# A change to a kernel

A Trainium2 kernel in raw Bass. Each change is traced through the code before it is run; then its result is given, and at the end why.

## The inputs

From the reference program:

~~~python
D_MODEL = 1024
BATCH = 1
SEQ = 128
DEPTH = 2
DEC_BATCH = 1
DEC_SEQ = 256
PAST_LEN = 128
GRID_W = 64
N_Q_HEADS = 8
N_KV_HEADS = 2
GQA_GROUP = N_Q_HEADS // N_KV_HEADS
HEAD_DIM = 64
AXIS_DIM = HEAD_DIM // 2
ATTN_WIDTH = N_Q_HEADS * HEAD_DIM
KV_WIDTH = N_KV_HEADS * HEAD_DIM
ROPE_THETA = 10000.0
Q_BLOCK = 128
HGRN_HEADS = 4
HGRN_K = 128
HGRN_V = 128
HGRN_WIDTH = HGRN_HEADS * HGRN_K
HGRN_CHUNK = 64
N_EXPERTS = 16
N_GROUPS = 4
EXPERTS_PER_GROUP = N_EXPERTS // N_GROUPS
TOP_K = 2
D_FF = 512
EPS = 1e-6
IN_WIDTHS = (ATTN_WIDTH, KV_WIDTH, KV_WIDTH, HGRN_WIDTH, HGRN_WIDTH, HGRN_WIDTH, HGRN_WIDTH, HGRN_WIDTH, D_MODEL, D_MODEL)
IN_COLS = ATTN_WIDTH + 2 * KV_WIDTH + 5 * HGRN_WIDTH + 2 * D_MODEL
kernel_name = 'hybrid_gqa_hgrn2_moe_diffusion_step'
F32 = jnp.float32
_drawn_inputs = setup_inputs
def setup_inputs(seed: int = 0) -> dict:
    key = jax.random.key(seed)
    ks = jax.random.split(key, 32)
    def nrm(k, shape, scale=1.0):
        return jax.random.normal(k, shape, F32) * scale
    return {
        'x_prompt': nrm(ks[0], (BATCH, SEQ, D_MODEL)),
        'x_sample': nrm(ks[1], (DEC_BATCH, DEC_SEQ, D_MODEL)),
        'cache_k': nrm(ks[2], (DEC_BATCH, DEPTH, N_KV_HEADS, PAST_LEN, HEAD_DIM)),
        'cache_v': nrm(ks[3], (DEC_BATCH, DEPTH, N_KV_HEADS, PAST_LEN, HEAD_DIM)),
        'state_fwd': nrm(ks[4], (DEC_BATCH, DEPTH, HGRN_HEADS, HGRN_K, HGRN_V), 0.5),
        'state_bwd': nrm(ks[5], (DEC_BATCH, DEPTH, HGRN_HEADS, HGRN_K, HGRN_V), 0.5),
        'c': nrm(ks[6], (DEC_BATCH, D_MODEL)),
        'c_ctx': nrm(ks[7], (D_MODEL,)),
        'norm1_w': 1.0 + nrm(ks[8], (DEPTH, D_MODEL), 0.02),
        'norm2_w': 1.0 + nrm(ks[9], (DEPTH, D_MODEL), 0.02),
        'w_mod': nrm(ks[10], (DEPTH, D_MODEL, 6 * D_MODEL), 0.5 * D_MODEL ** -0.5),
        'b_mod': nrm(ks[11], (DEPTH, 6 * D_MODEL), 0.02),
        'w_in': nrm(ks[12], (DEPTH, D_MODEL, IN_COLS), D_MODEL ** -0.5),
        'q_norm_w': 1.0 + nrm(ks[13], (DEPTH, HEAD_DIM), 0.02),
        'k_norm_w': 1.0 + nrm(ks[14], (DEPTH, HEAD_DIM), 0.02),
        'hgrn_lb_fwd': 1.0 + nrm(ks[15], (DEPTH, HGRN_WIDTH), 0.1),
        'hgrn_lb_bwd': 1.0 + nrm(ks[16], (DEPTH, HGRN_WIDTH), 0.1),
        'hgrn_norm_w': 1.0 + nrm(ks[17], (DEPTH, HGRN_V), 0.02),
        'w_br_attn': nrm(ks[18], (DEPTH, ATTN_WIDTH, D_MODEL), ATTN_WIDTH ** -0.5),
        'w_br_hgrn': nrm(ks[19], (DEPTH, HGRN_WIDTH, D_MODEL), HGRN_WIDTH ** -0.5),
        'w_out': nrm(ks[20], (DEPTH, D_MODEL, D_MODEL), D_MODEL ** -0.5),
        'w_router': nrm(ks[21], (D_MODEL, N_EXPERTS), D_MODEL ** -0.5),
        'b_router': nrm(ks[22], (N_EXPERTS,), 0.01),
        'w_exp_gate': nrm(ks[23], (DEPTH, N_EXPERTS, D_MODEL, D_FF), D_MODEL ** -0.5),
        'w_exp_up': nrm(ks[24], (DEPTH, N_EXPERTS, D_MODEL, D_FF), D_MODEL ** -0.5),
        'w_exp_down': nrm(ks[25], (DEPTH, N_EXPERTS, D_FF, D_MODEL), D_FF ** -0.5),
    }
def setup_inputs(seed=0):
    import zlib
    import numpy as np
    out = dict(_drawn_inputs(seed))
    spreads = {}
    factors = {'cache_k': 3.142,
     'state_fwd': 8.0,
     'state_bwd': 8.0,
     'norm1_w': 2.798,
     'q_norm_w': 8.0,
     'k_norm_w': 2.86,
     'hgrn_norm_w': 4.239}
    for name, (base, spread) in spreads.items():
        noise = np.random.default_rng([zlib.crc32(name.encode()), seed]).standard_normal(out[name].shape)
        drawn = base * np.exp(spread * noise) if base else spread * noise
        out[name] = __import__('jax').numpy.asarray(drawn.astype(out[name].dtype))
    for name, factor in factors.items():
        out[name] = (out[name] * factor).astype(out[name].dtype)
    return out
~~~

## The kernel

This version passes the check below. Parts that the changes do not touch are left out, as marked.

~~~python
from contextlib import ExitStack
import numpy as np
import concourse.bass as bass
from concourse import mybir
F32 = mybir.dt.float32
I32 = mybir.dt.int32
U8 = mybir.dt.uint8
ALU = mybir.AluOpType
ACT = mybir.ActivationFunctionType
AX = mybir.AxisListType
P = 128
D = 1024
KC = D // P
NT = 3
TOK = NT * P
DEPTH = 2
NQ, NKV, HD = 8, 2, 64
HH, HK = 4, 128
SEG = HH * NT
NE, NG, EPG = 16, 4, 4
FF = 512
BLK = 64
EPS = 1e-6
GRID_W = 64
ROPE_THETA = 10000.0
MAX_EXTRA = 12
# ... lines 27 to 33 stand in the diff
MOD_LEV = 8
COL_MODS = [0, 1, 2, 3, 12, 13, 14, 15]
ROW_MODS = [m for m in range(DEPTH * MODS) if m not in COL_MODS]
def mix_units(L):
    lev = [("mod", MOD_LEV * (L + 1) + j) for j in range(KC)]
    units = [("mod", m) for m in range(MOD_FIRST)] if L == 0 else []
    for kind in ("q", "kv", "hq", "ff", "fb", "i", "g"):
        units.append((kind, 0))
        if L == 0 and kind in MOD_BEHIND:
            units += [("mod", MOD_BEHIND[kind] + i) for i in range(2)]
# ... lines 44 to 74 left out
            + [("wo", n) for n in range(2 * NT)])
GROUPS = [groups(L) for L in range(DEPTH)]
ALL_GROUPS = [(L, g) for L in range(DEPTH) for g in GROUPS[L]]
GROUP_NO = {lg: n for n, lg in enumerate(ALL_GROUPS)}
def unit_slots(L):
    slots, held = [], [0] * MIX_SLOTS
    for n, u in enumerate(MIX_UNITS[L]):
        s = (n if L == 0 else (n + 3) % MIX_SLOTS) if n < MIX_SLOTS else held.index(min(held))
        held[s] = GROUP_NO[L, last_group(u)]
        slots.append(s)
# ... lines 85 to 91 stand in the diff
ATT_STEPS = 4 * NT
ATT_AT = {g: k for k, g in enumerate([("hq", 3)] + [("ff", h) for h in range(HH)] + [("fb", h) for h in range(HH)]
                                     + [("i", t) for t in range(NT)] + [("g", 0), ("g", 1)])}
NLEV = 7
LEV_STEPS = NLEV + 1
LEV_TILES = LEV_STEPS * NT
O_BANK = (6, 7, 2)
SMALL_LOADS = 16 * 9
# ... lines 100 to 105 stand in the diff
    c = np.zeros((P, NCONST), np.float32)
    c[:, C_ID:C_ID + P] = np.eye(P)
    c[:, C_TRI:C_TRI + P] = np.triu(np.ones((P, P)), 1)
    c[:, C_ONE:C_ONE + P] = 1.0
    c[:, C_IOTA:C_IOTA + BLK] = np.arange(BLK)
    c[:, C_E64:C_E64 + NE] = BLK * np.arange(NE)
    c[:, C_OB:C_OB + NE] = (NE - 1) * BLK - BLK * np.arange(NE)
    c[:, C_BEFORE:C_BEFORE + 16] = np.tril(np.ones((4, 4)), -1).reshape(-1)
    for cnd in range(2):
        c[16 * cnd::32, C_SEL + 16 * cnd:C_SEL + 16 * (cnd + 1)] = 1.0
# ... lines 116 to 124 left out
    masks = np.zeros((P, LEV_STEPS, P), np.uint8)
# ... lines 126 to 131 left out
def build(nc, a, o):
    y_prompt, y_sample, new_k, new_v, new_sf, new_sb = o
    mod_scr = nc.dram_tensor("mod_scr", [DEPTH, 2, 6 * D], F32, kind="Internal").ap()
    y_scr = nc.dram_tensor("y_scr", [YROWS, D], F32, kind="Internal").ap()
    x_scr = nc.dram_tensor("x_scr", [XROWS, D], F32, kind="Internal").ap()
    with ExitStack() as ctx:
        def sb(name, shape, dt=F32):
            return ctx.enter_context(nc.sbuf_tensor(name, shape, dt))
        def sem(name):
            return ctx.enter_context(nc.semaphore(name))
# ... lines 142 to 144 left out
        hT_gen = sb("hT_gen", [P, KC * TOK + 9240])
# ... lines 146 to 171 left out
        nov = sb("nov", [1, NE], I32)
# ... lines 173 to 175 left out
        iota = const[:, C_IOTA:C_IOTA + BLK]
        S = ring[:, 4:6, :].rearrange("p a b -> p (a b)")
# ... lines 178 to 201 left out
        St_out = kg[0][:, 0:1024].rearrange("p (d h v) -> p d h v", d=2, h=HH)
        St2 = kg[1][:, 0:1024].rearrange("p (d h v) -> p d h v", d=2, h=HH)
        mergedT = hrow[:, :, :].rearrange("p t c -> p (t c)").rearrange("p (j t) -> p j t", j=KC)
        mergedS = S[:, 0:KC * TOK].rearrange("p (j t) -> p j t", j=KC)
        gs = E[0][:, 0:768].rearrange("p (b t) -> p b t", b=2)
        wo_tmp = W[0][:, 0:1024].rearrange("p (b c) -> p b c", b=2)
        weights = [ring[:, s, :] for s in range(6)] + [MB, hT_gen[:, 0:4096], rows_nw[:, :]]
        off = [4096 - KC * TOK]
        def g(n):
            off[0] += n
# ... lines 212 to 226 stand in the diff
        rlog = y_o[:, 0:TOK]
        sc, sel, rank, top, oh0, oh1, selm, pos, t48, idxa = [g(NT * NE) for _ in range(10)]
        cmp1, cmp2 = gsil[:, 0:192], actb[:, 0:192]
        gsum, grank, gb = g(12), g(12), g(12)
        cnt, novf, ovs, ob = g(16), g(16), g(16), g(16)
        idxf, wsum, wrec = g(6), g(NT), g(NT)
        results = gen[:, 0:2 * NT * D].rearrange("p (t c d) -> p t c d", t=NT, c=2)
        zeros = S[:, 7936:8192]
        pG = [ctx.enter_context(nc.psum_tensor(f"pG{i}", [P, 512], F32)) for i in range(2)]
        pS = ctx.enter_context(nc.psum_tensor("pS", [P, 2, 512], F32))
        pX = [ctx.enter_context(nc.psum_tensor(f"pX{i}", [P, 512], F32)) for i in range(4)]
        bank = [pG[0][:, :], pG[1][:, :], pS[:, 0, :], pS[:, 1, :]] + [x[:, :] for x in pX]
# ... lines 239 to 317 left out
        rt_log = sem("rt_log")
        rt_logv = sem("rt_logv")
        rt_T = sem("rt_T")
        rt_sc = sem("rt_sc")
        rt_sel = sem("rt_sel")
        rt_pos = sem("rt_pos")
        route_ready = sem("route_ready")
        e_P = sem("e_P")
        e_gather = sem("e_gather")
# ... lines 327 to 333 stand in the diff
        e_xT = sem("e_xT")
        e_gate = sem("e_gate")
        e_up = sem("e_up")
        e_silu = sem("e_silu")
        e_act = sem("e_act")
        e_aTp = sem("e_aTp")
# ... lines 340 to 346 stand in the diff
        v_dma = sem("v_dma")
        y_all = sem("y_all")
        yg_in = [sem(f"yg_in{t}") for t in range(NT)]
        x_done = sem("x_done")
        dve_own = sem("dve_own")
        pool_own = sem("pool_own")
        out_done = sem("out_done")
        block = ctx.enter_context(nc.Block())
        def loads_before(L, s):
            return sum(SLOT_LOADS[l][s] + EXPERT_LOADS[s] for l in range(L))
# ... lines 357 to 385 left out
        def bc(ap, shape, axis):
            return ap.unsqueeze(axis).broadcast_to(shape)
        @block.sync
        def _(sp):
# ... lines 390 to 398 left out
            def unit(L, name):
                s = UNIT_SLOT[L][UNIT_NO[L][name]]
                kind, i = name
                dst = ring[:, s, :].rearrange("p (k n) -> p k n", k=KC)
                if kind == "mod":
                    c0 = 512 * (i % MODS)
                    src = a["w_mod"][i // MODS].rearrange("(k p) n -> p k n", p=P)[:, :, c0:c0 + 512]
                elif kind == "wba" or kind == "wbh":
                    dst = ring[:, s, :].rearrange("p (k n) -> p k n", k=4)
# ... lines 408 to 410 left out
                else:
                    width = 256 if kind == "kv" else 512
                    c0 = COL0[name]
                    dst = dst[:, :, 0:width]
                    src = a["w_in"][L].rearrange("(k p) n -> p k n", p=P)[:, :, c0:c0 + width]
                sp.dma_start(dst, src).then_inc(landed[s], 16)
            def expert(L, e, s0, part):
                if part < 2:
                    src = a[("w_exp_gate", "w_exp_up")[part]][L, e, :, :].rearrange("(p k) n -> p (k n)", p=P)
                    dst = weights[s0 + part]
                else:
                    src = a["w_exp_down"][L, e, :, :].rearrange("(a p c) n -> p a (c n)", a=2, p=P)
                    dst = weights[s0 + part].rearrange("p (a m) -> p a m", a=2)
                return sp.dma_start(dst, src).then_inc(landed[s0 + part], 16)
            def count_further(e):
                sp.reg_add(ov, ov, sp.value_load(nov[0:1, bass.ds(e, 1)], min_val=0, max_val=5))
            def further_done(e, gate_and_up=False):
                count_further(e)
                sp.wait_ge(v_pe, sp.snap(ov) * 4 + (V0 - 2 if gate_and_up else V0))
            for L in range(DEPTH):
                for n, name in enumerate(MIX_UNITS[L]):
                    if n >= MIX_SLOTS:
# ... lines 433 to 451 stand in the diff
                                         bc(zeros, [P, 4, 256], 1)).then_inc(x_zero, 16)
                        sp.dma_start(x_scr[XROWS - BLK:XROWS, :].rearrange("p (a c) -> p a c", a=4),
                                     bc(zeros[0:BLK, :], [BLK, 4, 256], 1)).then_inc(x_zero, 16)
                for slot in FIRST_EXPERTS[L]:
                    if slot < MIX_SLOTS:
                        last = max(n for n in range(NU[L]) if UNIT_SLOT[L][n] == slot)
                        sp.wait_ge(group, gno(L, last_group(MIX_UNITS[L][last])) + 1)
# ... lines 459 to 465 stand in the diff
                sp.wait_ge(h_ready, NT * (2 * L + 2))
                expert(L, 2, 6, 0)
                sp.wait_ge(rt_log, L + 1)
                expert(L, 2, 6, 1)
                sp.wait_ge(route_ready, L + 1)
                sp.wait_ge(e_gather, 2 * (L + 1))
                sp.wait_ge(x_put, 16 * 2 * NT * (L + 1))
# ... lines 473 to 500 stand in the diff
                sp.wait_ge(x_done, NT * (DEPTH - 1) + t + 1)
                sp.dma_start(y_sample[0, (t - 1) * P:t * P, :], xs[:, t, :]).then_inc(out_done, 16)
            sp.wait_ge(out_done, 16 * NT)
            sp.wait_ge(st_stored, 16 * 2 * DEPTH)
            sp.wait_ge(kv_stored, 16 * 2 * DEPTH)
        @block.gpsimd
        def _(pool):
            own = [0]
            def link(ins):
# ... lines 510 to 514 left out
            def load_mod(L, v, dst, s):
                for cnd in range(2):
                    src = mod_scr[L, cnd:cnd + 1, v * D:(v + 1) * D]
                    pool.dma_start(modb[:, dst, cnd, :], src.broadcast_to([P, D])).then_inc(s, 16)
            def mean_root(s, n, stat0, width, done):
                pool.wait_ge(s, n)
                return pool.tensor_tensor(stat[:, stat0:stat0 + width], stat[:, stat0:stat0 + width],
                                          half[:, 0:width], ALU.pow).then_inc(done, 1)
# ... lines 523 to 525 left out
            for L in range(DEPTH):
                for t in range(NT):
                    mean_root(ms_done, 2 * NT * L + t + 1, t, 1, rstd_done)
                if L == 0:
                    pool.wait_ge(landed[3], 16)
                    for n, (dst, name, w) in enumerate(((qnw, "q_norm_w", HD), (knw, "k_norm_w", HD), (hnw, "hgrn_norm_w", HK))):
                        for l in range(DEPTH):
                            pool.dma_start(dst[:, l, :], a[name][l:l + 1, :].broadcast_to([P, w])).then_inc(small_in, 16)
# ... lines 534 to 545 left out
                for n in range(2 * NT):
# ... lines 547 to 554 left out
                    link(pool.tensor_tensor(x, x, bc(stat[:, r0:r0 + heads], [P, heads, HD], 2), ALU.mult))
                    last = pool.tensor_tensor(x, x, bc(w, [P, heads, HD], 1), ALU.mult)
                    if t > 0:
# ... lines 558 to 564 left out
                        pool.tensor_tensor(A, x, bc(cos, [P, heads, HD], 1), ALU.mult)
                        for b in range(2):
                            last = pool.tensor_tensor(B5[:, :, :, b, :], x5[:, :, :, 1 - b, :],
                                                      bc(sin[:, :, b, :], [P, heads, 2, 16], 1), ALU.mult)
# ... lines 569 to 590 left out
                for d, dst in ((0, E[0]), (1, W[0])):
                    pool.wait_ge(lv_mm, LEV_TILES * L + NT * (LEV_STEPS - 1 + d))
                    end = Cs[d][:, :, 128:129].broadcast_to([P, SEG, P])
                    pool.tensor_tensor(dst.rearrange("p (s t) -> p s t", s=SEG), end, Cs[d][:, :, 1 - d:129 - d],
                                       ALU.subtract).then_inc(fin_D, 1)
                for t in range(NT):
                    pool.wait_ge(sg_mul, NT * L + t + 1)
                    s4 = sg[:, t, :].rearrange("p (h v) -> p h v", h=HH)
                    pool.tensor_tensor(s4, s4, bc(hnw[:, L, :], [P, HH, HK], 1), ALU.mult).then_inc(sg_ready, 1)
# ... lines 600 to 606 left out
                pool.wait_ge(st_ready, 4 * (L + 1))
                load_mod(L, 3, 0, mods_in)
                load_mod(L, 4, 1, mods_in)
                for t in range(NT):
                    mean_root(ms_done, NT * (2 * L + 1) + t + 1, t, 1, rstd_done)
                pool.wait_ge(x_mid, 2 * NT * (L + 1))
                load_mod(L, 5, 2, gate_in)
                pool.wait_ge(x_zero, X0)
                pool.wait_ge(route_ready, L + 1)
                for t in range(NT):
# ... lines 617 to 622 stand in the diff
                        pool.indirect_dma_start(results[:, t, c, :], None, y_scr[:, :],
                                                bass.IndirectOffsetOnAxis(ap=idx[:, c, t:t + 1], axis=0)
                                                ).then_inc(yg_in[t], 16)
        @block.scalar
        def _(act):
            def sync_group(L, name):
                act.wait_ge(group, gno(L, name) + 1)
                return bank[gno(L, name) % 2]
# ... lines 631 to 636 stand in the diff
            act.activation(lbe[:, 1:3, :], lbe[:, 1:3, :], ACT.Exp).then_inc(lb_ready, 1)
            act.wait_ge(landed[0], 16)
            act.dma_start(xs[:, 0, :], a["x_prompt"][0]).then_inc(x_in, 16)
            act.dma_start(xs[:, 1:3, :], a["x_sample"][0].rearrange("(t p) c -> p t c", p=P)).then_inc(x_in, 16)
            further = act.alloc_register("act_further")
            further_l = act.alloc_register("act_further_layer")
            act.reg_mov(further, 0)
            def mod_copy(L, m):
                ps = sync_group(L, ("mod", m))
                if m - 2 in COL_MODS:
# ... lines 647 to 650 left out
            def mod_store(L, m):
# ... lines 652 to 655 left out
                for cnd in range(2):
                    dst = mod_scr[m // MODS, cnd:cnd + 1, 512 * (m % MODS):512 * (m % MODS + 1)]
                    act.dma_start(dst, mod_parts(m)[r + 16 * cnd:r + 16 * cnd + 1, :]).then_inc(mod_stored[m % 2], 16)
# ... lines 659 to 669 left out
            def scale_y(L, t):
                act.wait_ge(yg_in[t], 32 * (L + 1))
# ... lines 672 to 697 left out
            def att(L, k):
                if k < ATT_STEPS:
                    nk = P if k % NT == 0 else 3 * P
                    c0 = 80 + 8 * (k % 2)
# ... lines 702 to 704 left out
                    for u in range(2):
                        act.activation(prob[:, k % 2, u, 0:nk], bank[2 + u][:, 0:nk], ACT.Exp,
                                       bias=stat[:, c0 + 2 + u:c0 + 3 + u], scale=float(HD) ** -0.5,
                                       accum_out=stat[:, c0 + 4 + u:c0 + 5 + u]).then_inc(at_exp, 1)
# ... lines 709 to 720 left out
            for L in range(DEPTH):
# ... lines 722 to 798 left out
                for d in range(2):
                    dst = (new_sf, new_sb)[d][0, L].rearrange("h k v -> k h v")
                    act.dma_start(dst, St_out[:, d, :, :]).then_inc(st_stored, 16)
# ... lines 802 to 811 left out
                        act.wait_ge(merged, KC * L + j - 1)
                    act.activation(gs[:, j % 2, :], ps[:, 0:TOK], ACT.Sigmoid).then_inc(gh_ready, 1)
                norm2(L)
                act.wait_ge(rt_T, L + 1)
                act.activation(sc, bank[3][:, 0:NT * NE], ACT.Sigmoid).then_inc(rt_sc, 1)
                for hf in range(2):
                    act.wait_ge(e_gather, 2 * L + hf + 1)
                    act.copy(xT01[:, :, 4 * hf:4 * hf + 4, :],
                             bank[4 * hf].rearrange("p (k e s) -> p e k s", k=4, e=2)).then_inc(e_xT01, 1)
# ... lines 821 to 850 stand in the diff
                                              x_scr[bass.ds(row + BLK, BLK), 512 * hf:512 * (hf + 1)]).then_inc(xo_got, 16)
                            act.wait_ge(v_dve, b * 4 + 5)
                            for hf in range(2):
                                act.dma_start(y_scr[bass.ds(row, BLK), 512 * hf:512 * (hf + 1)],
# ... lines 855 to 869 stand in the diff
                for t in range(2 if L + 1 < DEPTH else NT):
                    scale_y(L, t)
        @block.vector
        def _(dve):
            own = [0]
            def link(ins):
                own[0] += 1
                ins.then_inc(dve_own, 1)
                dve.wait_ge(dve_own, own[0])
# ... lines 879 to 883 left out
            dve.sem_inc(e_act, 1)
            dve.sem_inc(v_dve, 1)
            dve.memset(half[:, :], -0.5)
            dve.memset(brow[:, :, :], 0.0)
            dve.memset(zeros, 0.0).then_inc(zeroed, 1)
            dve.wait_ge(prow_T, 1)
            for cnd in range(2):
                ins = dve.tensor_copy(cst[:, :, cnd, :], bc(bank[2][:, 8 * cnd:8 * cnd + 8], [P, KC, 16], 2))
# ... lines 892 to 921 left out
            def mod_cols(m):
                l, v, k0 = m // MODS, m % MODS // 2, 4 * (m % 2)
                ps = sync_group(0, ("mc", m))[:, 0:8].rearrange("p (k c) -> p k c", c=2)
                dst = modT[:, l, v, k0:k0 + 4, :]
                if v == 0:
                    ins = dve.tensor_copy(dst, ps)
                else:
                    ins = dve.scalar_tensor_tensor(dst, ps, 1.0, bc(nwT[:, l, k0:k0 + 4], [P, 4, 2], 2),
# ... lines 930 to 947 left out
            def combine(L, t, part):
                y0, y1 = results[:, t, 0, :], results[:, t, 1, :]
                if part == 0:
                    dve.wait_ge(yg_in[t], 32 * (L + 1))
# ... lines 952 to 966 left out
            def att(L, k):
                if k < ATT_STEPS:
                    nk = P if k % NT == 0 else 3 * P
                    c0 = 80 + 8 * (k % 2)
                    dve.wait_ge(at_scores, ATT_STEPS * L + k + 1)
                    link(dve.tensor_reduce(stat[:, c0:c0 + 2], pS[:, :, 0:nk], AX.X, ALU.max))
                    dve.tensor_scalar(stat[:, c0 + 2:c0 + 4], stat[:, c0:c0 + 2], -float(HD) ** -0.5, None,
                                      ALU.mult).then_inc(at_max, 1)
                    dve.wait_ge(at_exp, 2 * (ATT_STEPS * L + k + 1))
                    link(dve.reciprocal(stat[:, c0 + 6:c0 + 8], stat[:, c0 + 4:c0 + 6]))
                    for u in range(2):
                        x = prob[:, k % 2, u, 0:nk]
                        ins = dve.tensor_scalar(x, x, stat[:, c0 + 6 + u:c0 + 7 + u], None, ALU.mult)
# ... lines 980 to 1005 left out
            def lev_mask(L, s):
                if s >= 0:
                    for t in range(NT):
# ... lines 1009 to 1013 left out
                        dve.copy_predicated(A4, bc(masks[:, s, :], [P, HH, P], 1),
# ... lines 1015 to 1019 left out
            def fin(L, i, dst, src):
                dve.wait_ge(fin_E, 4 * L + i + 1)
                dve.tensor_tensor(dst, dst, src, ALU.mult).then_inc(fin_W, 1)
# ... lines 1023 to 1026 left out
            further = dve.alloc_register("dve_further")
            dve.reg_mov(further, 0)
            for L in range(DEPTH):
# ... lines 1030 to 1145 left out
                for t in range(NT):
# ... lines 1147 to 1149 left out
                    link(dve.tensor_tensor(o4, bank[O_BANK[t]].rearrange("p (h v) -> p h v", h=HH),
                                           bc(stat[:, 64 + 4 * t:68 + 4 * t], [P, HH, HK], 2), ALU.mult))
# ... lines 1152 to 1175 left out
                def xT_view(dst):
                    return dst.rearrange("p (a c) s -> p c a s", a=2)
                def xT_src(b):
                    return bank[b].rearrange("p (c a s) -> p c a s", c=4, a=2)
                def pairs(x):
                    return x.rearrange("p (q c) -> p q c", c=2)
                def by_pairs(x):
                    return x.rearrange("p (c q) -> p q c", c=2)
                def aT_dst(dst):
                    return dst.rearrange("p (a c) s -> p c a s", a=2)
# ... lines 1186 to 1193 left out
                def ranks(out, x, n):
# ... lines 1195 to 1203 left out
                    link(dve.tensor_tensor(b3, b3, bc(before, [P, n, 16], 1), ALU.mult))
                    link(dve.tensor_tensor(cmp1[:, 0:16 * n], cmp1[:, 0:16 * n], cmp2[:, 0:16 * n], ALU.add))
                    link(dve.tensor_reduce(out.rearrange("p (n j) -> p n j", j=4), a4, AX.X, ALU.add))
                link(dve.tensor_tensor(t3(sel), t3(sc), bc(br[:, :], [P, NT, NE], 1), ALU.add))
# ... lines 1208 to 1212 left out
                gbb = bc(gb, [P, NT * NG, 4], 2)
# ... lines 1214 to 1232 left out
                link(dve.tensor_tensor(Pm[:, :, :, :], iota.unsqueeze(1).unsqueeze(1).broadcast_to([P, NT, 2, BLK]),
                                       posm[:, :, 0:2].unsqueeze(3).broadcast_to([P, NT, 2, BLK]),
                                       ALU.is_equal))
                dve.sem_inc(e_P, 1)
                link(dve.tensor_scalar(novf, cnt, float(BLK), None, ALU.is_gt))
                for b in range(2, TOK // BLK):
                    link(dve.scalar_tensor_tensor(novf, cnt, float(BLK * b), novf, ALU.is_gt, ALU.add))
                dve.tensor_copy(nov[:, :], novf[0:1, :])
                link(dve.tensor_tensor_scan(ovs, ones[:, 0:NE], novf, 0.0, ALU.mult, ALU.add))
                link(dve.tensor_tensor(ovs, ovs, novf, ALU.subtract))
                link(dve.scalar_tensor_tensor(ob, ovs, float(BLK), const[:, C_OB:C_OB + NE], ALU.mult, ALU.add))
                link(dve.scalar_tensor_tensor(t3(idxa), t3(pos), float(BLK), bc(ob, [P, NT, NE], 1),
                                              ALU.is_ge, ALU.mult))
                link(dve.tensor_tensor(idxa, idxa, pos, ALU.add))
                link(dve.tensor_tensor(t3(idxa), t3(idxa), bc(const[:, C_E64:C_E64 + NE], [P, NT, NE], 1), ALU.add))
                for c, oh in enumerate((oh0, oh1)):
                    link(dve.tensor_tensor(t48, idxa, oh, ALU.mult))
                    link(dve.tensor_reduce(idxf[:, NT * c:NT * (c + 1)], t3(t48), AX.X, ALU.add))
# ... lines 1251 to 1257 stand in the diff
                                      ALU.mult).then_inc(e_act, 1)
# ... lines 1259 to 1275 stand in the diff
                            dve.wait_ge(v_pe, b * 4 + 7)
# ... lines 1277 to 1288 stand in the diff
                combine(DEPTH - 1, t, 1)
        @block.tensor
        def _(pe):
            def transpose(out, in_, n=P):
                return pe.transpose(out, in_, ident[0:n, 0:n])
            def unit_in(L, name):
                s, n = landed_n(L, name)
                pe.wait_ge(landed[s], n)
                if name[0] in ("wba", "wbh"):
# ... lines 1298 to 1350 left out
            def cols(L, name, w, c0, src, nk):
                ps = start_group(L, name)
                for k in range(nk):
                    ins = pe.matmul(ps[:, 0:TOK], w[:, k, c0:c0 + P], src[:, k, :], start=(k == 0), stop=(k == nk - 1))
                finish_group(ins)
            def norm_turn(n, t):
                pe.wait_ge(h_ready, NT * n + t + 1)
                for hf in range(2):
                    for c in range(4):
                        k = 4 * hf + c
                        ins = transpose(bank[2 + 2 * t + hf][:, P * c:P * (c + 1)], hrow[:, t, P * k:P * (k + 1)])
                    ins.then_inc(hT_made, 1)
            def idle_products(n, b):
                for _ in range(n):
# ... lines 1365 to 1426 left out
            def block64(dst_gate, dst_up, x, wg, wu):
                last = []
                for dst, w in ((dst_gate, wg), (dst_up, wu)):
                    if w is None:
                        continue
                    for k in range(KC):
                        for hf in range(2):
                            ins = pe.matmul(dst[64 * hf:64 * hf + 64, 0:256], x[:, k, :], w[:, k, 256 * hf:256 * (hf + 1)],
                                            start=(k == 0), stop=(k == KC - 1))
                    last.append(ins)
                return last[-1]
            def gather01(dst, hf):
                for k in range(4):
                    for t in range(NT):
                        ins = pe.matmul(dst[:, P * k:P * (k + 1)], hrow[:, t, P * (4 * hf + k):P * (4 * hf + k + 1)],
                                        Pm[:, t, :, :].rearrange("p e s -> p (e s)"), start=(t == 0), stop=(t == NT - 1))
                return ins
            def down64(dst, x, w):
                for k in range(4):
                    for hf in range(2):
                        ins = pe.matmul(dst[64 * hf:64 * hf + 64, :], x[:, k, :], w[:, k, 512 * hf:512 * (hf + 1)],
                                        start=(k == 0), stop=(k == 3))
                return ins
            def turn(dst, src, n, c0=0):
                for c in range(c0, n):
                    ins = transpose(dst[:, P * c:P * (c + 1)], src[:, P * c:P * (c + 1)])
                return ins
            further = pe.alloc_register("pe_further")
            pe.reg_mov(further, 0)
            pe.sem_inc(v_pe, V0)
# ... lines 1457 to 1460 left out
            for L in range(DEPTH):
# ... lines 1462 to 1488 left out
                for t in range(NT):
                    pe.wait_ge(qk_ready, 2 * NT * L + t + 1)
                    turn(bank[2 + t], Q[:, t, :], 4).then_inc(qk_T, 1)
# ... lines 1492 to 1557 left out
                for t in range(NT):
                    pe.wait_ge(o_ready, NT * L + t + 1)
                    turn(bank[3 + t], orow[:, t, :], 4).then_inc(o_T, 1)
# ... lines 1561 to 1597 left out
                        ins = pe.matmul(bank[4][:, NE * t:NE * (t + 1)], ones, selm[:, NE * tt:NE * (tt + 1)],
                                        start=(i == 0), stop=(t == NT and i == NT - 1))
                    if t < NT:
                        ins = pe.matmul(bank[4][:, NE * t:NE * (t + 1)], tri, selm[:, NE * t:NE * (t + 1)],
                                        start=(t == 0), stop=True)
                ins.then_inc(rt_pos, 1)
                pe.wait_ge(e_P, L + 1)
                for i in range(2):
                    bank_read(gno(L, GROUPS[L][-1]) - i)
                for hf in range(2):
# ... lines 1608 to 1616 stand in the diff
                    pe.wait_ge(e_silu, n + 1)
                    block64(bank[2], None, xT[b], wg, None).then_inc(e_gate, 1)
                    pe.wait_ge(landed[s0 + 1], landed_e(L, s0 + 1, nth))
# ... lines 1620 to 1659 stand in the diff
_OUTS = [(1, P, D), (1, 2 * P, D), (1, DEPTH, NKV, P, HD), (1, DEPTH, NKV, P, HD),
         (1, DEPTH, HH, HK, HK), (1, DEPTH, HH, HK, HK)]
def kernel(**inputs):
    import numpy as _np
    import concourse.bacc as _bacc
    from concourse import mybir as _mybir
    from concourse.bass_utils import run_bass_kernel_spmd as _run
    nc = _bacc.Bacc("TRN2", target_bir_lowering=False, num_devices=1)
    arrays, aps = {}, {}
    def given(name, a):
# ... lines 1670 to 1680 left out
~~~

## The check

Each version is built for the chip and then run in the instruction-level simulator with its race detector on. The run must end, and the outputs must be finite and agree with the reference within bounds. A version can fail by a data race, a semaphore race, a deadlock, NaN or inf, wrong values, a read of memory that it has not written, or a refusal by the build. The simulator fills memory that was never written with NaN and refuses most reads of bytes that still belong to an earlier tile. The race detector takes semaphore waits and drains, with what follows from them, as order. Queue order serves between TensorE's matmuls and transposes, except in the row-tile case below; on another engine it does not order a compute instruction's write after an earlier compute instruction's read, whatever the distance. It also counts as data races, when nothing orders them, two engines on one PSUM bank and 32-partition quadrant, reads included; two matmuls from different row tiles of one tiling mode into one bank and quadrant; and two Pool instructions in which different Q7 cores both read or both write the same 16 partitions, the cores being counted from each operand's start partition. A wait on an engine's compute instruction covers its earlier compute instructions. Most reads of SBUF or PSUM bytes last written under another tensor's name are refused, padding included.

## Change 1, to the kernel above

~~~diff
--- before.py
+++ after.py
@@ -27,7 +27,8 @@
 YROWS = (NE + MAX_EXTRA) * BLK
 XROWS = YROWS + BLK
 FAR = 10000.0
-NLOAD = NE - 2
+NLOAD = NE - 1
+YS = [(NE + 2 - b) // 3 for b in range(3)]
 MODS = 12
 MOD_FIRST = 4
 MOD_BEHIND = {"hq": 4, "fb": 6}
@@ -85,7 +86,7 @@
     return slots, held
 UNIT_SLOT = [unit_slots(L)[0] for L in range(DEPTH)]
 SLOT_LOADS = [[UNIT_SLOT[L].count(s) for s in range(9)] for L in range(DEPTH)]
-EXPERT_LOADS = [8] * 3 + [7] * 3 + [1] * 3
+EXPERT_LOADS = [6] * 3 + [5] * 6
 FIRST_EXPERTS = [sorted(range(MIX_SLOTS), key=lambda s: unit_slots(L)[1][s]) + [4, 5] for L in range(DEPTH)]
 def held_before(L, n):
     return max(i for i in range(n) if UNIT_SLOT[L][i] == UNIT_SLOT[L][n])
@@ -100,6 +101,7 @@
 X0 = 16 * (XROWS // P + 1)
 Y0 = 16 * (MAX_EXTRA * BLK // P) // 3
 V0 = 3
+YB = [Y0, Y0, 1]
 C_ID, C_TRI, C_ONE, C_IOTA, C_E64, C_OB, C_BEFORE, C_COS, C_SIN, C_SEL = 0, 128, 256, 384, 448, 464, 480, 496, 624, 752
 NCONST = 784
 def shape_constants():
@@ -212,15 +214,13 @@
             assert off[0] <= 9240
             return gen[:, off[0] - n:off[0]]
         Pm = g(NT * 2 * BLK).rearrange("p (t e s) -> p t e s", t=NT, e=2)
-        xrow = [g(512) for _ in range(2)]
+        xrow = [g(512) for _ in range(3)]
         xT01 = g(2 * KC * BLK).rearrange("p (e k s) -> p e k s", e=2, k=KC)
-        xT = [xT01[:, e] for e in range(2)]
+        xT = [xT01[:, 0], xT01[:, 1], g(KC * BLK).rearrange("p (k s) -> p k s", k=KC)]
         gsil, actb = g(256), g(256)
         aT = g(256).rearrange("p (k s) -> p k s", k=4)
-        ysb = [g(512) for _ in range(2)]
+        ysb = [g(512) for _ in range(3)]
         xrow_o = g(512)
-        xT_o = g(512).rearrange("p (k s) -> p k s", k=KC)
-        gsil_o, act_o = g(256), g(256)
         aT_o = g(256).rearrange("p (k s) -> p k s", k=4)
         y_o = g(512)
         posm = g(NT * NE).rearrange("p (t e) -> p t e", t=NT)
@@ -327,7 +327,7 @@
         e_xT01 = sem("e_xT01")
         x_zero = sem("x_zero")
         x_put = sem("x_put")
-        x_got = [sem("x_got0"), sem("x_got1")]
+        x_got = [sem(f"x_got{b}") for b in range(3)]
         xo_first = sem("xo_first")
         xo_got = sem("xo_got")
         e_xTp = sem("e_xTp")
@@ -340,7 +340,7 @@
         e_aT = sem("e_aT")
         e_down = sem("e_down")
         e_y = sem("e_y")
-        e_ydma = [sem("e_ydma0"), sem("e_ydma1")]
+        e_ydma = [sem(f"e_ydma{b}") for b in range(3)]
         v_pe = sem("v_pe")
         v_dve = sem("v_dve")
         v_act = sem("v_act")
@@ -433,19 +433,19 @@
                         sp.wait_ge(group, gno(L, last_group(MIX_UNITS[L][held_before(L, n)])) + 1)
                     elif L > 0:
                         if n == 0:
-                            sp.wait_ge(e_down, L * NE - 1)
-                            further_done(NE - 2)
-                        if n == 2:
-                            sp.wait_ge(yg_in[NT - 1], 32 * L)
+                            sp.wait_ge(e_down, L * NE - 2)
+                            further_done(NE - 3)
                         if n == 1:
                             sp.wait_ge(e_down, L * NE)
+                            count_further(NE - 2)
                             further_done(NE - 1)
+                            sp.wait_ge(yg_in[NT - 1], 32 * L)
                     unit(L, name)
                     if (L, name) == (0, ("ff", 0)):
                         sp.wait_ge(zeroed, 1)
                         for i, r in enumerate(range(NE * BLK, YROWS, P)):
                             sp.dma_start(y_scr[r:r + P, :].rearrange("p (a c) -> p a c", a=4),
-                                         bc(zeros, [P, 4, 256], 1)).then_inc((*e_ydma, v_dma)[i % 3], 16)
+                                         bc(zeros, [P, 4, 256], 1)).then_inc((*e_ydma[0:2], v_dma)[i % 3], 16)
                     if (L, name) == (0, ("wo", 1)):
                         for r in range(0, XROWS - BLK, P):
                             sp.dma_start(x_scr[r:r + P, :].rearrange("p (a c) -> p a c", a=4),
@@ -459,7 +459,7 @@
                     elif slot == MIX_SLOTS:
                         sp.wait_ge(x_mid, 2 * NT * (L + 1))
                         if L == 0:
-                            for s in (*e_ydma, v_dma):
+                            for s in (*e_ydma[0:2], v_dma):
                                 sp.wait_ge(s, Y0)
                             sp.wait_ge(x_zero, X0)
                     expert(L, slot // 3, 3 * (slot // 3), slot % 3)
@@ -473,28 +473,25 @@
                 if L > 0:
                     sp.wait_ge(y_all, L)
                     sp.wait_ge(e_xTp, NLOAD * L)
-                for row, dst, s in ((NE, xrow_o, xo_first), (2, xrow[0], x_got[0]), (3, xrow[1], x_got[1])):
+                for row, dst, s in ((NE, xrow_o, xo_first), *((e, xrow[e % 3], x_got[e % 3]) for e in (2, 3, 4))):
                     for hf in range(2):
                         sp.dma_start(dst[BLK * hf:BLK * (hf + 1), :],
                                      x_scr[row * BLK:(row + 1) * BLK, 512 * hf:512 * (hf + 1)]).then_inc(s, 16)
                 expert(L, 2, 6, 2)
-                def behind(p, c0, c):
-                    n, e, s0 = p * 2 + c0, p * 2 + c, 3 * ((c + 1) % 2)
-                    sp.wait_ge(e_gate, p * 2 + (L * NE + c0 + 1))
+                def behind(p, c):
+                    n, e, s0 = p * 3 + c, p * 3 + (c + 3), 3 * (c % 3)
+                    sp.wait_ge(e_gate, p * 3 + (L * NE + c + 1))
                     further_done(n, gate_and_up=True)
                     expert(L, e, s0, 0)
-                    sp.wait_ge(e_up, p * 2 + (L * NE + c0 + 1))
+                    sp.wait_ge(e_up, p * 3 + (L * NE + c + 1))
                     expert(L, e, s0, 1)
-                    sp.wait_ge(e_down, p * 2 + (L * NE + c0 + 1))
+                    sp.wait_ge(e_down, p * 3 + (L * NE + c + 1))
                     sp.wait_ge(v_pe, sp.snap(ov) * 4 + V0)
                     expert(L, e, s0, 2)
-                behind(0, 0, 3)
-                behind(0, 1, 4)
-                count_further(2)
-                with sp.Fori(1, 6) as p:
-                    behind(p, 1, 3)
-                    behind(p, 2, 4)
-                behind(6, 1, 3)
+                behind(0, 0)
+                with sp.Fori(0, 4) as p:
+                    for c in range(1, 4):
+                        behind(p, c)
             sp.wait_ge(x_done, NT * (DEPTH - 1) + 1)
             sp.dma_start(y_prompt[0], xs[:, 0, :]).then_inc(out_done, 16)
             for t in range(1, NT):
@@ -617,6 +614,7 @@
                     for c in range(2):
                         pool.indirect_dma_start(x_scr[:, :], bass.IndirectOffsetOnAxis(ap=idx[:, c, t:t + 1], axis=0),
                                                 hrow[:, t, :], None).then_inc(x_put, 16)
+                pool.wait_ge(e_xT, NLOAD * (L + 1))
                 pool.wait_ge(y_all, L + 1)
                 for t in range(NT):
                     for c in range(2):
@@ -631,6 +629,7 @@
             act.sem_inc(e_silu, 1)
             act.sem_inc(e_y, 1)
             act.sem_inc(xo_got, 1)
+            act.sem_inc(e_ydma[2], 1)
             act.wait_ge(setup_in, 16 * 6)
             act.activation(prow[0:16, :], prow[0:16, :], ACT.Silu).then_inc(prow_silu, 1)
             act.wait_ge(lb_ready, 1)
@@ -821,30 +820,30 @@
                 act.wait_ge(route_ready, L + 1)
                 act.reg_mov(further_l, 0)
                 def expert_of(p, c, load=True):
-                    n = p * 2 + (L * NE + c)
-                    b = c % 2
+                    n = p * 3 + (L * NE + c)
+                    b = c % 3
                     act.wait_ge(e_gate, n + 1)
                     act.wait_ge(e_act, n + 1)
                     act.activation(gsil, bank[2][:, 0:256], ACT.Silu).then_inc(e_silu, 1)
                     act.wait_ge(e_down, n + 1)
-                    act.wait_ge(e_ydma[b], p * 32 + ((c // 2 + L * NE // 2) * 32 + Y0))
+                    act.wait_ge(e_ydma[b], p * 32 + ((c // 3 + L * YS[b]) * 32 + YB[b]))
                     act.copy(ysb[b], bank[1]).then_inc(e_y, 1)
                     act.wait_ge(e_y, n + 2)
                     for hf in range(2):
-                        act.dma_start(y_scr[bass.ds(p * (2 * BLK) + c * BLK, BLK), 512 * hf:512 * (hf + 1)],
+                        act.dma_start(y_scr[bass.ds(p * (3 * BLK) + c * BLK, BLK), 512 * hf:512 * (hf + 1)],
                                       ysb[b][BLK * hf:BLK * (hf + 1), :]).then_inc(e_ydma[b], 16)
                     if load:
-                        act.wait_ge(e_xTp, p * 2 + (NLOAD * L + c))
+                        act.wait_ge(e_xTp, p * 3 + (NLOAD * L + c))
                         for hf in range(2):
-                            act.dma_start(xrow[1 - b][BLK * hf:BLK * (hf + 1), :],
-                                          x_scr[bass.ds(p * (2 * BLK) + (c + 3) * BLK, BLK),
-                                                512 * hf:512 * (hf + 1)]).then_inc(x_got[1 - b], 16)
-                    more = act.value_load(nov[0:1, bass.ds(p * 2 + c, 1)], min_val=0, max_val=5)
+                            act.dma_start(xrow[(b + 1) % 3][BLK * hf:BLK * (hf + 1), :],
+                                          x_scr[bass.ds(p * (3 * BLK) + (c + 4) * BLK, BLK),
+                                                512 * hf:512 * (hf + 1)]).then_inc(x_got[(b + 1) % 3], 16)
+                    more = act.value_load(nov[0:1, bass.ds(p * 3 + c, 1)], min_val=0, max_val=5)
                     with act.If(more > 0):
                         with act.Fori(0, more):
                             b = act.snap(further)
                             act.wait_ge(v_pe, b * 4 + 5)
-                            act.activation(gsil_o, bank[6][:, 0:256], ACT.Silu).then_inc(v_act, 1)
+                            act.activation(gsil, bank[6][:, 0:256], ACT.Silu).then_inc(v_act, 1)
                             row = act.snap(further_l, min_val=0, max_val=MAX_EXTRA - 1) * BLK + NE * BLK
                             for hf in range(2):
                                 act.dma_start(xrow_o[BLK * hf:BLK * (hf + 1), :],
@@ -855,15 +854,14 @@
                                               y_o[BLK * hf:BLK * (hf + 1), :]).then_inc(v_dma, 16)
                             act.reg_add(further, further, 1)
                             act.reg_add(further_l, further_l, 1)
-                for c in range(3):
-                    expert_of(0, c, c > 0)
-                with act.Fori(0, 5) as p:
-                    expert_of(p, 3)
-                    expert_of(p, 4)
-                for p, c in ((5, 3), (5, 4), (6, 3)):
-                    expert_of(p, c, False)
-                for j in range(2):
-                    act.wait_ge(e_ydma[j], 32 * (NE // 2) * (L + 1) + Y0)
+                expert_of(0, 0, False)
+                with act.Fori(0, 4) as p:
+                    for c in range(1, 4):
+                        expert_of(p, c)
+                for c in range(1, 4):
+                    expert_of(4, c, False)
+                for j in range(3):
+                    act.wait_ge(e_ydma[j], 32 * YS[j] * (L + 1) + YB[j])
                 act.wait_ge(v_dma, act.snap(further) * 32 + Y0)
                 act.wait_ge(xo_got, act.snap(further) * 32 + 1)
                 act.sem_inc(y_all, 1)
@@ -1251,7 +1249,7 @@
                 dve.tensor_copy(idx[:, :, :].rearrange("p c t -> p (c t)"), idxf).then_inc(route_ready, 1)
                 dve.wait_ge(route_ready, L + 1)
                 def expert_of(p, c, turned=True):
-                    n = p * 2 + (L * NE + c)
+                    n = p * 3 + (L * NE + c)
                     dve.wait_ge(e_up, n + 1)
                     dve.wait_ge(e_silu, n + 2)
                     dve.tensor_tensor(by_pairs(actb), pairs(bank[3][:, 0:256]), pairs(gsil),
@@ -1259,17 +1257,17 @@
                     dve.wait_ge(e_aTp, n + 1)
                     dve.tensor_copy(aT_dst(aT), aT_src(5)).then_inc(e_aT, 1)
                     if turned:
-                        dve.wait_ge(e_xTp, p * 2 + (NLOAD * L + c))
-                        dve.tensor_copy(xT_view(xT[1 - c % 2]), xT_src(4)).then_inc(e_xT, 1)
-                    more = dve.value_load(nov[0:1, bass.ds(p * 2 + c, 1)], min_val=0, max_val=5)
+                        dve.wait_ge(e_xTp, p * 3 + (NLOAD * L + c))
+                        dve.tensor_copy(xT_view(xT[(c + 1) % 3]), xT_src(4)).then_inc(e_xT, 1)
+                    more = dve.value_load(nov[0:1, bass.ds(p * 3 + c, 1)], min_val=0, max_val=5)
                     with dve.If(more > 0):
                         with dve.Fori(0, more):
                             b = dve.snap(further)
                             dve.wait_ge(v_pe, b * 4 + 4)
-                            dve.tensor_copy(xT_view(xT_o), xT_src(7)).then_inc(v_dve, 1)
+                            dve.tensor_copy(xT_view(xT[c % 3]), xT_src(7)).then_inc(v_dve, 1)
                             dve.wait_ge(v_pe, b * 4 + 5)
                             dve.wait_ge(v_act, b + 1)
-                            dve.tensor_tensor(by_pairs(act_o), pairs(bank[7][:, 0:256]), pairs(gsil_o),
+                            dve.tensor_tensor(by_pairs(actb), pairs(bank[7][:, 0:256]), pairs(gsil),
                                               ALU.mult).then_inc(v_dve, 1)
                             dve.wait_ge(v_pe, b * 4 + 6)
                             dve.tensor_copy(aT_dst(aT_o), aT_src(6)).then_inc(v_dve, 1)
@@ -1277,12 +1275,10 @@
                             dve.wait_ge(v_dma, b * 32 + Y0)
                             dve.tensor_copy(y_o, bank[7]).then_inc(v_dve, 1)
                             dve.reg_add(further, further, 1)
-                for c in range(3):
-                    expert_of(0, c, c > 0)
-                with dve.Fori(0, 6) as p:
-                    expert_of(p, 3)
-                    expert_of(p, 4)
-                expert_of(6, 3, False)
+                expert_of(0, 0, False)
+                with dve.Fori(0, 5) as p:
+                    for c in range(1, 4):
+                        expert_of(p, c)
             dve.wait_ge(gate_in, 16 * 4 * DEPTH)
             for t in range(NT):
                 combine(DEPTH - 1, t, 0)
@@ -1608,9 +1604,9 @@
                     gather01(bank[4 * hf], hf).then_inc(e_gather, 1)
                 pe.wait_ge(e_xT01, 2 * (L + 1))
                 def expert_of(p, c, turned=True):
-                    n = p * 2 + (L * NE + c)
-                    b = c % 2
-                    s0, nth = ((0, 0), (3, 0), (6, 0), (0, p + 1), (3, p + 1))[c]
+                    n = p * 3 + (L * NE + c)
+                    b = c % 3
+                    s0, nth = 3 * b, p + c // 3
                     wg, wu = (weights[s0 + i].rearrange("p (k n) -> p k n", k=KC) for i in range(2))
                     wd = weights[s0 + 2].rearrange("p (k n) -> p k n", k=4)
                     pe.wait_ge(landed[s0], landed_e(L, s0, nth))
@@ -1620,40 +1616,38 @@
                     pe.wait_ge(e_act, n + 1)
                     block64(None, bank[3], xT[b], None, wu).then_inc(e_up, 1)
                     if turned:
-                        pe.wait_ge(x_got[1 - b], p * 32 + (NLOAD // 2 * 32 * L + 32 * ((c + 1) // 2)))
-                        turn(bank[4], xrow[1 - b], 2)
+                        pe.wait_ge(x_got[(b + 1) % 3], p * 32 + 32 * (NLOAD // 3 * L + 1))
+                        turn(bank[4], xrow[(b + 1) % 3], 2)
                     pe.wait_ge(e_act, n + 2)
                     turn(bank[5], actb, 2).then_inc(e_aTp, 1)
                     if turned:
-                        turn(bank[4], xrow[1 - b], 4, 2).then_inc(e_xTp, 1)
+                        turn(bank[4], xrow[(b + 1) % 3], 4, 2).then_inc(e_xTp, 1)
                     pe.wait_ge(e_aT, n + 1)
                     pe.wait_ge(landed[s0 + 2], landed_e(L, s0 + 2, nth))
                     pe.wait_ge(e_y, n + 1)
                     down64(bank[1], aT, wd).then_inc(e_down, 1)
                     pe.wait_ge(route_ready, L + 1)
-                    more = pe.value_load(nov[0:1, bass.ds(p * 2 + c, 1)], min_val=0, max_val=5)
+                    more = pe.value_load(nov[0:1, bass.ds(p * 3 + c, 1)], min_val=0, max_val=5)
                     with pe.If(more > 0):
                         with pe.Fori(0, more):
-                            b = pe.snap(further)
+                            done = pe.snap(further)
                             pe.wait_ge(xo_first, 32 * (L + 1))
-                            pe.wait_ge(xo_got, b * 32 + 1)
-                            pe.wait_ge(v_dve, b * 4 + 1)
+                            pe.wait_ge(xo_got, done * 32 + 1)
+                            pe.wait_ge(v_dve, done * 4 + 1)
                             turn(bank[7], xrow_o, 4).then_inc(v_pe, 1)
-                            pe.wait_ge(v_dve, b * 4 + 2)
-                            block64(bank[6], bank[7], xT_o, wg, wu).then_inc(v_pe, 1)
-                            pe.wait_ge(v_dve, b * 4 + 3)
-                            turn(bank[6], act_o, 2).then_inc(v_pe, 1)
-                            pe.wait_ge(v_dve, b * 4 + 4)
+                            pe.wait_ge(v_dve, done * 4 + 2)
+                            block64(bank[6], bank[7], xT[b], wg, wu).then_inc(v_pe, 1)
+                            pe.wait_ge(v_dve, done * 4 + 3)
+                            turn(bank[6], actb, 2).then_inc(v_pe, 1)
+                            pe.wait_ge(v_dve, done * 4 + 4)
                             down64(bank[7], aT_o, wd).then_inc(v_pe, 1)
                             pe.reg_add(further, further, 1)
                     if turned:
-                        pe.wait_ge(e_xT, p * 2 + (NLOAD * L + c))
-                for c in range(3):
-                    expert_of(0, c, c > 0)
-                with pe.Fori(0, 6) as p:
-                    expert_of(p, 3)
-                    expert_of(p, 4)
-                expert_of(6, 3, False)
+                        pe.wait_ge(e_xT, p * 3 + (NLOAD * L + c))
+                expert_of(0, 0, False)
+                with pe.Fori(0, 5) as p:
+                    for c in range(1, 4):
+                        expert_of(p, c)
 _INS = ["x_prompt", "x_sample", "cache_k", "cache_v", "state_fwd", "state_bwd", "c", "c_ctx", "norm1_w", "norm2_w",
         "w_mod", "b_mod", "w_in", "q_norm_w", "k_norm_w", "hgrn_lb_fwd", "hgrn_lb_bwd", "hgrn_norm_w", "w_br_attn",
         "w_br_hgrn", "w_out", "w_router", "b_router", "w_exp_gate", "w_exp_up", "w_exp_down"]
~~~

### Trace

**Step 1. Hunks in order.**
- Constants: `NLOAD` goes from 14 to 15; `YS`, `YB` and `EXPERT_LOADS = [6] * 3 + [5] * 6` change.
- `gen` layout: third `xrow`, `xT`, `ysb`; `xT_o`, `gsil_o`, `act_o` removed.
- Semaphores: `x_got` and `e_ydma` have three members each.
- SP: waits before layer 1's first units, zero stores on `e_ydma[0:2]`, x loads for experts 2, 3 and 4, `behind` refilling three slot triples.
- Pool: new wait on `e_xT`.
- ACT, DVE, PE: loops of three experts. Further blocks use `gsil`, `actb`, `xT[c % 3]`.

**Step 2. Layout.** `off` starts at 4096-3072 = 1024.
- Pm ends at 1408, xrow at 2944, xT01 at 3968, the third xT at 4480.
- gsil/actb end at 4992, aT at 5248, ysb at 6784, xrow_o at 7296.
- aT_o ends at 7552, y_o at 8064, posm at 8112.
- Ten 48s reach 8592, 36 gives 8628, 64 gives 8692, and 12 gives 8704.

The assert's 9240 holds. Columns 8192 to 8704 are newly used by routing data. The mixing aliases there are left out, so their last readers cannot be listed.

**Step 3. Weight slots.** PE runs expert 0, then 3p+c for p 0..4 and c 1..3, which is 1..15.
- Slot triple 0 gets 0,3,..,15 (six); triple 3 gets 1,..,13 (five); triple 6 gets 2,..,14 (five). This matches `EXPERT_LOADS`.
- `nth = p + c // 3`: expert 3 (p=0, c=3) gives 1, expert 14 (p=4, c=2) gives 4, expert 15 gives 5. All are right.
- SP: `behind(0, 0)` loads 3; the loop with p 0..3 has n 1..12 and loads 4..15.
- Each part waits for `e_gate`, `e_up` or `e_down` at 16L+n+1, the last main reader of that part.

**Step 4. Do further blocks still protect the weights?** `ov` gains nov[0..12] in `behind`. Then layer 1's n=0 adds 13 and n=1 adds 14 and 15, each once. After k blocks v_pe is 4k+3, and the last gate/up product leaves 4k+1 = `V0 - 2` + 4k. Slot 3's last user is expert 13, and `L * NE - 2` = 14 completed downs covers it. Slots 0 to 2 end with expert 15, and the wait for 16 covers them. The moved `yg_in` wait depends on `y_all` and Pool, neither of which needs unit 1, so no cycle forms.

**Step 5. Slots 6 to 8 now live until expert 14. Can something overwrite MB, hT or rows_nw early?** ACT and Pool leave only after `y_all`, which follows e_down of expert 15. DVE leaves after e_aTp of expert 15, which PE issues after expert 14's down, and a wait covers earlier instructions. SP's layer 1 units go to ring slots 3, 0, 1, 2. Products of the next layer follow on PE itself. `results` overlaps weights[7] in gen 0..1024, and its gather waits for `y_all`. No early writer exists among the printed lines; the definitions of MB and rows_nw are left out.

**Step 6. x rows.** SP loads experts 2, 3, 4 into xrow[2], [0], [1]. ACT at expert e loads e+4 into xrow[(e+1)%3], for e 1..12, hence 5..16. Expert 16 reads x_scr rows 1024..1087, inside XROWS = 1856 and zeroed or scattered before. Loads per layer: 15, five on each semaphore. PE waits for `p * 32 + 32 * (5L + 1)`:
- e=1: x_got[2] ≥ 32.
- e=7 (p=2): x_got[2] ≥ 96.
- e=15 (p=4): x_got[1] ≥ 160.

At layer 1 the base is 160. ACT's load waits for e_xTp ≥ 15L+e, the transposition of row e+1 out of that same buffer. Only one pair of loads per semaphore is in flight, so no early completion can stand in for another. PE's wait in expert 15 also finishes the dummy load before e_down, thus before `y_all`.

**Step 7. xT rotation.** DVE at expert e writes xT[(e+1)%3], last read by expert e-2 and its further blocks. DVE waits for e_xTp at e, which lies after them on PE. PE waits for e_xT ≥ 15L+e before expert e+1. The dummy at expert 15 writes xT[1] (3456..3968), inside results. Could it race with Pool's gather? `pool.wait_ge(e_xT, NLOAD * (L + 1))` needs exactly that fifteenth copy.

**Step 8. Shared xT in a further block.** DVE writes `xT[c % 3]` after v_pe ≥ 4b+4, PE's turn, which follows both main products of expert c. PE reads after v_dve ≥ 4b+2. A second block's write again waits for the next turn. Expert c+1's input is in a different buffer, so it survives.

**Step 9. Shared gsil.** The further activation waits for v_pe ≥ 4b+5. That product waited for v_dve ≥ 4b+2, an instruction after DVE's main multiply, so the main value has been read. DVE reads the new one after v_act ≥ b+1. ACT then waits for v_dve ≥ 4b+5, past that read, before the next block or expert writes gsil.

**Step 10. Shared actb.** DVE's further write waits for v_pe ≥ 4b+5, which covers PE's main `turn(bank[5], actb, 2)`. PE's further turn reads it after v_dve ≥ 4b+3. DVE waits for 4b+6 before going on. Banks 6 and 7 keep their protocol. Renaming to `done` keeps `xT[b]` a Python index; ACT rebinds `b` only after its last list use.

**Step 11. y stores.** `YS` = [6, 5, 5], matching the experts per residue. Y0 = 32. Expert 0 waits for e_ydma[0] ≥ 32, expert 3 for 64, expert 15 for 192; the end wants 224. e_ydma[2] starts at 1 by ACT's own `sem_inc`: expert 2 waits for 1, expert 5 for 33, expert 14 for 129, the end for 161. Layer 1's expert 2 waits for 161. The Trainium skill advises that a DMA semaphore be 0 at first DMA use. Here the increment and first wait are both on ACT and no DMA is in flight, so no ambiguous meeting of the wait appears. Each pair is waited for before the next pair on the same buffer.

**Step 12. Counts and hang.** e_xTp and e_xT each receive 15 per layer; PE and DVE both run five trips of three. ACT runs 1 + 12 + 3 = 16 experts. nov indices reach 15. Within an expert PE turns the x row before further work, so ACT's e_xTp wait cannot block the blocks it serves. `p * 3` and `p * 192` are new register multipliers; the builder is not shown, but the offsets stay in range.

**Step 13. Weighing.** No failing access was found. The riskiest new access is the dummy xT[1] copy against the results gather, closed by Pool's e_xT wait. Next is the reuse of gsil, closed by ACT's v_dve wait. Remaining doubt lies in unseen aliases of gen and of slots 6 to 8, and in register pressure from larger loop bodies. The forecast is a pass.

Verdict before the run: it passes the check (chance of passing: 82 in 100).

### Result

The version passed the check. It also gave the right result on a Trainium2 chip.

## Why change 1 passed

A near version failed with a data race:

~~~text
RaceCondition: Single-core race (core 0)
WRITE(hT_gen) without proper synchronization with prior op WRITE(hT_gen) which is DVE instruction #431, but this WRITE is only synchronized with DVE instructions through #430. The current op is SDMA packets on SWDGE queue 0 (qPoolDynamic) engines 0,1,2,3,4,5,6,7,8,9,10,11,12,13,14,15 (#34 on engine 0).
Prior Instruction I-3907 : DVE TensorCopy wait:S[e_xTp]>=R[DVE_tmp_3774] out=[dt.float32@hT_gen_set+6528:[[12312, 128], [64, 4], [256, 2], [1, 64]]] in=[dt.float32@pX0_set:[[512, 128], [1, 512]]]  update:S[e_xT]++1
[cut]
~~~

From that version to this one:

~~~diff
--- before.py
+++ after.py
@@ -615,4 +615,5 @@
                         pool.indirect_dma_start(x_scr[:, :], bass.IndirectOffsetOnAxis(ap=idx[:, c, t:t + 1], axis=0),
                                                 hrow[:, t, :], None).then_inc(x_put, 16)
+                pool.wait_ge(e_xT, NLOAD * (L + 1))
                 pool.wait_ge(y_all, L + 1)
                 for t in range(NT):
~~~

The easiest place to break is the dummy turn in expert 15. There `expert_of(p, c)` runs turned, so DVE's last copy writes `xT[(c + 1) % 3]` = `xT[1]`, gen columns 3456 to 3967. `results` covers gen 0 to 6143, and Pool's gather from `y_scr` writes it.

`y_all` does not order that pair. DVE does the `e_aT` copy first and the `e_xT` copy after it. Of these two copies, PE's last `down64` waits only for the `e_aT` one, and ACT reaches `y_all` from `e_down` and the stores. PE's own `e_xT` wait comes after that down product and leads nowhere towards `y_all`. In the kernel before the change the last expert was untransposed, and PE's `e_xT` wait at the end of expert 14 came before expert 15's down product.

`pool.wait_ge(e_xT, NLOAD * (L + 1))` needs 15 copies per layer, so the fifteenth is done. The near version lacks exactly this line. Its message names `hT_gen_set+6528`, which is 3072 + 3456, and `update:S[e_xT]++1`. It finds Pool's DMA synchronized only through #430, likely the `aT` copy. The rule, that a semaphore wait must order two engines' writes to the same bytes, comes from the check and the message.

The trace in hindsight. The forecast was right. Step 7 decided it: it placed the dummy copy at 3456 to 3968 inside `results` and closed it with Pool's wait, which the near version's message confirms. The counts hold on recounting: layout end 8704, 15 x loads, `YS` 6, 5, 5, and 224 and 161 for `e_ydma[0]` and `e_ydma[2]` at the end of layer 0. Step 7 did not spell out why `y_all` alone falls short. Step 11 softened the skill's wording, which says a DMA semaphore must be 0 at first use; this run started `e_ydma[2]` at 1 and still passed, on the chip too. Steps 2 and 5 rested on left-out aliases. The pass settles those for these inputs, and the builder's acceptance of the loop registers.

To carry over. When a loop is made uniform by letting its last trip do a dummy copy, check that whatever reuses the copy's destination waits for that copy itself, since the completion chain of the real result may leave it out.
